# A change to a kernel

A Trainium2 kernel in raw Bass for eight cores. Each change is traced through the code before it is run; then its result is given, and at the end why.

## The inputs

From the reference program:

~~~python
D_MODEL = 1024
BATCH = 8
SEQ = 2048
DEPTH = 4
CTX_LEN = 256
GRID_W = 64
HEAD_DIM = 64
N_Q_HEADS = 8
N_KV_HEADS = 2
Q_PER_KV = N_Q_HEADS // N_KV_HEADS
ATTN_WIDTH = N_Q_HEADS * HEAD_DIM
KV_WIDTH = N_KV_HEADS * HEAD_DIM
POOL_WINDOWS = (2, 4, 8, 16)
N_POOL_GROUPS = len(POOL_WINDOWS)
POOL_WIDTH = D_MODEL - ATTN_WIDTH
POOL_GROUP_DIM = POOL_WIDTH // N_POOL_GROUPS
IN_WIDTH = ATTN_WIDTH + 2 * KV_WIDTH + POOL_WIDTH
MIX_WIDTH = ATTN_WIDTH + POOL_WIDTH
WINDOW = 128
Q_BLOCK = 128
ROPE_BASE = 10000.0
ROPE_FREQS = HEAD_DIM // 4
D_FF_DENSE = 2816
N_EXPERTS = 8
TOP_K = 2
D_FF_EXPERT = 3584
N_DENSE = (DEPTH + 1) // 2
N_MOE = DEPTH // 2
ALPHA = (2 * DEPTH) ** 0.25
BETA = (8 * DEPTH) ** -0.25
LN_EPS = 1e-6
NEG_INF = -1e30
kernel_name = "hybrid_pool_window_gqa_moe_dit"
def setup_inputs(seed: int = 0) -> dict:
    key = jax.random.key(seed)
    ks = jax.random.split(key, 24)
    nrm = jax.random.normal
    f32 = jnp.float32
    d = D_MODEL
    return {
        "x": nrm(ks[0], (BATCH, SEQ, d), f32),
        "c": nrm(ks[1], (BATCH, d), f32),
        "ctx": nrm(ks[2], (BATCH, CTX_LEN, d), f32),
        "c_ctx": nrm(ks[3], (d,), f32),
        "w_ada": nrm(ks[4], (DEPTH, d, 6 * d), f32) * (0.5 * d ** -0.5),
        "b_ada": nrm(ks[5], (DEPTH, 6 * d), f32) * 0.02,
        "w_in": nrm(ks[6], (DEPTH, d, IN_WIDTH), f32) * d ** -0.5,
        "w_pool": nrm(ks[7], (DEPTH, N_POOL_GROUPS, POOL_GROUP_DIM, POOL_GROUP_DIM), f32) * POOL_GROUP_DIM ** -0.5,
        "pool_scale": 1.0 + 0.02 * nrm(ks[8], (DEPTH, POOL_WIDTH), f32),
        "sink": 0.5 * nrm(ks[9], (DEPTH, N_Q_HEADS), f32),
        "w_out": nrm(ks[10], (DEPTH, MIX_WIDTH, d), f32) * (BETA * MIX_WIDTH ** -0.5),
        "ln_g": 1.0 + 0.02 * nrm(ks[11], (DEPTH, 2, d), f32),
        "ln_b": 0.02 * nrm(ks[12], (DEPTH, 2, d), f32),
        "dense_w1": nrm(ks[13], (N_DENSE, d, D_FF_DENSE), f32) * d ** -0.5,
        "dense_w3": nrm(ks[14], (N_DENSE, d, D_FF_DENSE), f32) * d ** -0.5,
        "dense_w2": nrm(ks[15], (N_DENSE, D_FF_DENSE, d), f32) * (BETA * D_FF_DENSE ** -0.5),
        "router": nrm(ks[16], (N_MOE, d, N_EXPERTS), f32) * d ** -0.5,
        "moe_w1": nrm(ks[17], (N_MOE, N_EXPERTS, d, D_FF_EXPERT), f32) * d ** -0.5,
        "moe_w3": nrm(ks[18], (N_MOE, N_EXPERTS, d, D_FF_EXPERT), f32) * d ** -0.5,
        "moe_w2": nrm(ks[19], (N_MOE, N_EXPERTS, D_FF_EXPERT, d), f32) * (BETA * D_FF_EXPERT ** -0.5),
    }
~~~

## The kernel

This version passes the check below. Parts that the changes do not touch are left out, as marked.

~~~python
import numpy as np
import ml_dtypes
from contextlib import ExitStack
from itertools import chain
import concourse.bass as bass
import concourse.mybir as mybir
from concourse.bass_utils import run_bass_kernel_spmd
F32 = mybir.dt.float32
BF16 = mybir.dt.bfloat16
I32 = mybir.dt.int32
U32 = mybir.dt.uint32
AF = mybir.ActivationFunctionType
ALU = mybir.AluOpType
AX = mybir.AxisListType
D = 1024
KC = 8
NLAT = 2048
NCTX = 256
T = NLAT + NCTX
DEPTH = 4
TGS = [(0, 512), (512, 512), (1024, 512), (1536, 512), (2048, 256)]
NTILE = T // 128
POOL_WINDOWS = (2, 4, 8, 16)
FC_DENSE = 22
FC_MOE = 28
NEXP = 8
ALPHA = (2 * DEPTH) ** 0.25
LN_EPS = 1e-6
# ... lines 29 to 35 stand in the diff
NRW = 6
NRX = 10
BASE = 16512
SBUF_END = 229344
STOP = None
FULLFILL = False
class Tok:
    __slots__ = ("key", "sem", "val", "clock")
    def __init__(self, key, sem, val, clock):
        self.key, self.sem, self.val, self.clock = key, sem, val, clock
class DSem:
    __slots__ = ("key", "sem", "cnt")
    def __init__(self, key, sem):
        self.key, self.sem, self.cnt = key, sem, 0
class Reg:
    __slots__ = ("name", "w", "r", "ds")
    def __init__(self, name, ds=None):
        self.name, self.w, self.r, self.ds = name, None, {}, ds
# ... lines 54 to 57 left out
def _emit(E, item, v=None):
    waits, fns, sem, inc = item
# ... lines 60 to 63 left out
    if isinstance(fns, dict):
        fns = fns[v]
    if callable(fns):
        fns = [fns]
# ... lines 68 to 70 left out
    if sem is not None:
        ins.then_inc(sem, inc)
class Sched:
# ... lines 74 to 80 left out
    def dsem(self, name):
        if name not in self.dsems:
            self.dsems[name] = DSem("d_" + name, self.es.enter_context(
                self.nc.semaphore("dsem_%s%s" % (self.tag, name))))
        return self.dsems[name]
    def _deps(self, E, R, W, skip=None):
# ... lines 87 to 101 left out
    def _waits(self, E, deps):
        out = {}
        for t in sorted(deps, key=lambda t: -t.val):
            if E.seen.get(t.key, 0) >= t.val:
                continue
            out[t.key] = (t.sem, t.val)
# ... lines 108 to 117 left out
    def op(self, en, fns, R=(), W=()):
        E = self.eng[en]
        waits = self._waits(E, self._deps(E, R, W))
        E.cnt += 1
        self._push(E, (waits, fns, E.sem, 1))
        clock = dict(E.seen)
        clock[E.name] = E.cnt
        t = Tok(E.name, E.sem, E.cnt, clock)
        for r in R:
            r.r[E.name] = t
        for w in W:
            w.w = t
            w.r = {}
        return t
    def raw(self, en, fns, R=()):
        E = self.eng[en]
        waits = self._waits(E, self._deps(E, R, ()))
        self._push(E, (waits, fns, None, 0))
    def dma(self, qn, fn, R=(), W=(), ds=None, batch=False):
        E = self.eng[qn]
        ds = ds if ds is not None else W[0].ds
        waits = self._waits(E, self._deps(E, R, W, ds.key if batch else None))
        ds.cnt += 16
        self._push(E, (waits, fn, ds.sem, 16))
        t = Tok(ds.key, ds.sem, ds.cnt, dict(E.seen))
        for r in R:
            r.r[t.key] = t
        for w in W:
            w.w = t
            w.r = {}
        return t
# ... lines 149 to 152 left out
    def all_seen(self):
        full = {E.name: E.cnt for E in self.eng.values()}
        full.update({d.key: d.cnt for d in self.dsems.values()})
        return full
class Buf:
    __slots__ = ("ap", "reg")
    def __init__(self, ap, reg):
        self.ap, self.reg = ap, reg
class Ring:
    def __init__(self, bufs):
        self.bufs, self.i = bufs, 0
    def next(self):
        b = self.bufs[self.i % len(self.bufs)]
        self.i += 1
        return b
# ... lines 168 to 170 left out
    def reg(self, lo, hi, name, ds=None):
# ... lines 172 to 192 left out
def MM(out, lhsT, rhs, st=True, sp=True):
    return lambda h: h.matmul(out, lhsT, rhs, start=st, stop=sp)
def TR(out, in_, ident):
    return lambda h: h.transpose(out, in_, ident)
def ACTF(out, in_, func, **kw):
    return lambda h: h.activation(out=out, in_=in_, func=func, **kw)
def TT(out, a, b, op):
    return lambda h: h.tensor_tensor(out=out, in0=a, in1=b, op=op)
def TS(out, a, s1, s2, op0, op1=None):
    if op1 is None:
        return lambda h: h.tensor_scalar(out=out, in0=a, scalar1=s1, scalar2=None, op0=op0)
    return lambda h: h.tensor_scalar(out=out, in0=a, scalar1=s1, scalar2=s2, op0=op0, op1=op1)
def STT(out, a, s, b, op0, op1):
    return lambda h: h.scalar_tensor_tensor(out=out, in0=a, scalar=s, in1=b, op0=op0, op1=op1)
def RED(out, in_, op, axis=None):
    return lambda h: h.tensor_reduce(out=out, in_=in_, axis=(axis or AX.X), op=op)
def RECIP(out, in_):
    return lambda h: h.reciprocal(out=out, in_=in_)
def COPY(out, in_):
    return lambda h: h.tensor_copy(out=out, in_=in_)
def MEMSET(ap, v):
    return lambda h: h.memset(ap, v)
# ... lines 215 to 218 left out
def DMA(out, in_, **kw):
    return lambda h: h.dma_start(out=out, in_=in_, **kw)
def run(gen):
    for _ in gen:
        pass
class Bufs:
    def __init__(self, items):
        self.free = [(0.0, n, b) for n, b in enumerate(items)]
        self.n = len(items)
class Ev:
    def __init__(self):
        self.t = None
def OP(*need):
    return ("op", need)
def ANY(*need):
    return ("any", need)
def GET(pool):
    return ("get", pool)
def WAIT(ev):
    return ("ev", ev)
def LAT(t):
    return ("lat", t)
SQRT, SILU = 0.301, 0.501
TABLE_OF = {SQRT: "sqrt", SILU: "silu"}
class Flow:
# ... lines 244 to 248 left out
    def put(self, pool, item):
        pool.free.append((self.t, pool.n, item))
        pool.n += 1
    def set(self, ev):
        ev.t = self.t
# ... lines 254 to 259 left out
    def run(self, gens):
        t0 = min(self.at["pe"], self.at["dve"])
        live = [[n, g, t0, None] for n, g in enumerate(gens)]
        for T in live:
            self._step(T, None)
        while live:
# ... lines 266 to 303 left out
            assert best is not None, "tasks wait for one another"
# ... lines 305 to 316 left out
def build():
# ... lines 318 to 320 left out
        return nc.dram_tensor(name, list(shape), dt, kind="ExternalInput").ap()
    def dscr(name, shape, dt=F32):
        return nc.dram_tensor(name, list(shape), dt, kind="Internal").ap()
    xin = din("xin", [T, D])
    cc_d = din("cc", [128, KC, 2])
    bada_d = din("bada", [2, DEPTH, 6 * D])
# ... lines 327 to 338 left out
    w_ada = din("w_adaT", [DEPTH, 12, 2, 128, 4 * 512])
# ... lines 340 to 350 left out
    MODD = dscr("MODD", [DEPTH, 6, 2, D])
    S = Sched(nc, es, "")
    AR = Arena()
# ... lines 354 to 359 left out
    def buf(name, shape, dt, off, dsn=None, ar=AR, sch=None):
        t, size = place(name, shape, dt, off)
        ds = (sch or S).dsem(dsn) if dsn else None
        r = ar.reg(off, off + size, name, ds) if ar is not None else Reg(name, ds)
        return Buf(t[:], r)
    def ring(name, n, shape, dt, off, dsn=None, ar=AR, sch=None):
        size = int(np.prod(shape[1:])) * (4 if dt in (F32, I32, U32) else 2)
        return Ring([buf(name, shape, dt, off + i * size, (dsn + str(i)) if dsn else None, ar, sch)
                     for i in range(n)])
    cpos = [0]
    def const(name, shape, dt):
        t, size = place(name, shape, dt, cpos[0])
        cpos[0] += (size + 31) // 32 * 32
        assert cpos[0] <= 10240
        return t[:]
    constR = Reg("const", S.dsem("const"))
    IDB = const("idb", [128, 128], BF16)
    IDF = const("idf", [128, 128], F32)
    MASK = const("mask", [128, 384], BF16)
    TRI = const("tri", [128, 256], BF16)
    EDGE = const("edge", [128, 64], F32)
    RC = const("rc", [128, 32], F32)
    PSC = const("psc", [128, DEPTH * 4], F32)
    SK = const("sk", [128, DEPTH * 8], F32)
    ROUT = const("rout", [128, 2 * KC * NEXP], F32)
    CC = const("cc", [128, KC, 2], F32)
    CCB = const("ccb", [128, KC, 2], BF16)
    MODC = const("modc", [128, DEPTH, 64], F32)
# ... lines 388 to 394 left out
    PT_ = const("ptmp", [128, 2, 6, NEXP], F32)
    DSTF = const("dstf", [128, 6, 2], F32)
    DST = [const("dst%d" % i, [128, 1], U32) for i in range(2 * NTILE)]
    GW = const("gw", [128, NTILE, 2], F32)
    CNT = const("cnt", [128, NEXP], F32)
    NIF = const("nif", [128, 2, NEXP, 4], F32)
# ... lines 401 to 406 stand in the diff
    ccR, lgR, m8R, rtR, dstR, gwR, cntR, niR = [Reg(n) for n in ("cc", "lg", "m8", "rt", "dst", "gw", "cnt", "ni")]
    modcR = [Reg("modc%d" % i) for i in range(DEPTH)]
    moddR = [[Reg("modd%d_%d" % (i, w)) for w in range(6)] for i in range(DEPTH)]
    bstR = Ring([Buf(BST[:, i], Reg("bst%d" % i)) for i in range(4)])
    SM = Ring([Buf(SMT[:, i], Reg("sm%d" % i)) for i in range(8)])
    HdR = [Reg("Hd%d" % i) for i in range(NTILE)]
    O_VEC, O_A, O_Z, O_HL, O_XN, O_DYN = 10240, 26624, 63488, 79872, 96256, 102400
    O_RW, O_TMP = 181248, 205824
    VEC = [buf("vec%d" % i, [128, D], F32, O_VEC + i * 4096, "vec%d" % i) for i in range(4)]
    At, _ = place("A", [128, KC, T], BF16, O_A)
    At = At[:]
    Ar = [[AR.reg(O_A + k * T * 2 + i * 256, O_A + k * T * 2 + (i + 1) * 256, "A%d_%d" % (k, i))
           for i in range(NTILE)] for k in range(KC)]
    def new_A_regs():
        for k in range(KC):
            for i in range(NTILE):
                lo = O_A + k * T * 2 + i * 256
                Ar[k][i] = AR.reg(lo, lo + 256, "A%d_%d" % (k, i))
    def a_regs(ks, t0, n):
        return [Ar[k][i] for k in ks for i in range(t0 // 128, (t0 + n) // 128)]
# ... lines 427 to 430 left out
    PSB = es.enter_context(nc.psum_tensor("PSB", [128, 4096], F32))
    BK = [Buf(PSB[:, i * 512:(i + 1) * 512], Reg("bk%d" % i)) for i in range(8)]
    PR = Ring(BK[:6])
    PR8 = Ring(BK)
    TRB = (BK[6], BK[7])
    first = True
    for dst, src in ((CC, cc_d), (IDB, idb_d), (IDF, idf_d), (MASK, mask_d), (TRI, tri_d), (EDGE, edge_d),
                     (RC, rc_d), (PSC, psc_d), (SK, sink_d), (ROUT, rout_d)):
# ... lines 439 to 444 stand in the diff
                buf("bad", [128, 512], F32, O_TMP + 4096, "bad"))
    def ada_load(B, l, c):
        wb = B[0].next()
        for hf in range(2):
            S.dma("pool", DMA(wb.ap[:, hf * 4:(hf + 1) * 4, :].rearrange("p k n -> p (k n)"), w_ada[l, c, hf]),
                  W=[wb.reg], batch=True)
        return wb
    def ada_step(B, l, c, wb, PR):
        which, half = c // 2, c % 2
        bad = B[2]
        S.dma("sp", DMA(bad.ap[0:2, :], bada_d[:, l, c * 512:(c + 1) * 512]), W=[bad.reg])
        pb = PR.next()
        S.op("pe", [MM(pb.ap[0:2, :], CCB[:, k, :], wb.ap[:, k, :], k == 0, k == KC - 1) for k in range(KC)],
             R=[wb.reg, ccR], W=[pb.reg])
        rw = B[1].next()
        if which in (1, 4):
# ... lines 461 to 464 left out
        if which in (0, 1, 3, 4):
            wi = (0, 1, 3, 4).index(which)
# ... lines 467 to 477 left out
    def ada_gen(items, pr):
        B = ada_bufs()
        loads = []
        n = len(items)
        for j in range(min(3, n)):
            loads.append(ada_load(B, *items[j]))
        for j in range(n):
            ada_step(B, items[j][0], items[j][1], loads[j], pr)
            if j + 3 < n:
                loads.append(ada_load(B, *items[j + 3]))
            yield
# ... lines 489 to 492 left out
        last = (l == DEPTH - 1 and sub == 1)
        which = 2 if sub == 0 else 5
# ... lines 495 to 503 left out
    F = Flow()
# ... lines 505 to 508 left out
        for hf in range(2):
# ... lines 510 to 519 left out
    class Bnd:
        def __init__(self, l, sub, src, nxt, P, route=None, start=None):
# ... lines 522 to 644 left out
        def route_tile(self, i, s, z, zp, mv):
# ... lines 646 to 678 left out
            F.put(P["XF"], xf)
            yield OP(("dve", 0.2))
            S.op("dve", COPY(LG[:, i, :], lb.ap[:, 0:NEXP]), R=[lb.reg], W=[lgR])
            F.put(P["LG"], lb)
            rt["xb"][i] = xb
            F.set(self.done[i])
# ... lines 685 to 691 stand in the diff
        src = zt.ap.unsqueeze(1).to_broadcast([128, 3, D])
        for e in range(NEXP):
# ... lines 694 to 700 stand in the diff
        toks = [old.w] if old.w is not None else []
        for k, t in old.r.items():
            toks.extend(t if k == "*" else [t])
        base.r["*"] = toks
        new.r["*"] = []
        XY[which] = new
# ... lines 707 to 719 left out
        P = z_rings()
# ... lines 721 to 744 left out
        for kk in range(2):
# ... lines 746 to 758 left out
        for kk in range(2):
# ... lines 760 to 806 left out
        items, E.cap = E.cap, outer
# ... lines 808 to 822 left out
    def moe_prefetch(S_, l, n_ar):
        RW = ring("rw", NRW, [128, 2, KC, 128], BF16, O_RW, "rw", n_ar, S_)
# ... lines 825 to 830 left out
    def moe_pass(S_, p, l, XdR, n_ar, pre=None):
# ... lines 832 to 836 left out
        E, ESP = S_.eng["pe"], S_.eng["sp"]
# ... lines 838 to 840 left out
        aet, _ = place("ae", [128, KC, CAP], BF16, 137216)
# ... lines 842 to 845 left out
        AEr = [Reg("ae%d" % g, S_.dsem("ae%d" % g)) for g in range(3)]
# ... lines 847 to 850 left out
        G = [mk("g", [128, CAP], BF16, o) for o in goff]
# ... lines 852 to 986 left out
        st = {"l": l, "i": l // 2, "W2": [], "n13": 3 * FC_DENSE}
# ... lines 988 to 1018 left out
        for ev in need:
# ... lines 1020 to 1024 left out
        wb = st["wb"][j]
        t0 = g * 768 + sub * 384
# ... lines 1027 to 1046 left out
        for hf in range(2):
# ... lines 1048 to 1052 left out
        for ev in evs:
# ... lines 1054 to 1058 left out
    def mixer_weights(l, st=None):
        st = {} if st is None else st
# ... lines 1061 to 1065 left out
        return st
    def mixer_alloc(st):
        l = st["l"]
        for j in range(12, 17):
            st["W"].append(buf("win", [128, KC, 128], BF16, 102400 + (j - 12) * 2048, "wuv"))
            S.dma("pool", DMA(st["W"][j].ap.rearrange("p k n -> p (k n)"), w_inx[l, j]), W=[st["W"][j].reg], batch=True)
# ... lines 1072 to 1078 stand in the diff
        st["TMP"] = Bufs([(tm[0], tm[1])])
    def in_proj_tasks(st, P, ready):
        l = st["l"]
        last = (l == DEPTH - 1)
        out = []
        for g in range(len(TGS)):
            t0, n = TGS[g]
# ... lines 1086 to 1091 left out
        return out
    def in_proj_unit(st, P, g, c, need):
        for ev in need:
            yield WAIT(ev)
        yield WAIT(st["ready"])
        t0, n = TGS[g]
# ... lines 1098 to 1104 stand in the diff
                    for k in range(KC)], R=st["wqkR"] + ar, W=[pa.reg])
        if g == 4:
            yield OP(("act", 0.4))
            S.op("act", ACTF(dst.ap, pa.ap[:, :n], AF.Copy, scale=qs), R=[pa.reg], W=[dst.reg])
            F.put(P["G1"], (pa, pb))
            return
# ... lines 1111 to 1121 left out
    def v_unit(st, P, i, need):
        for ev in need:
            yield WAIT(ev)
        yield WAIT(st["ready"])
        pb, p2 = yield GET(P["G1"])
        yield OP(("pe", 0.5))
# ... lines 1128 to 1311 stand in the diff
        for j in range(4):
            S.dma("pool", DMA(st["WO"][j].ap, w_out[l, j * 256:(j + 1) * 256, :].rearrange("(a p) n -> p a n", p=128)),
                  W=[st["WO"][j].reg], batch=True)
    def out_proj(st, i, bs):
        for hf in range(2):
            S.op("pe", [MM(bs[hf].ap, At[:, k, i * 128:(i + 1) * 128],
# ... lines 1318 to 1324 left out
    run(ada_gen([(0, c) for c in range(4)], PR))
    rest = [(0, c) for c in range(4, 12)] + [(1, c) for c in range(12)]
    mx = mixer_weights(0)
# ... lines 1328 to 1330 left out
    P = psum_pools(z_rings(), 0, 2, 2)
    bnd = Bnd(0, 0, None, (0, 0), P)
    tiles = bnd.tasks(range(NTILE))
    F.run(tiles + in_proj_tasks(mx, P, bnd.done))
    for l in range(DEPTH):
        last = (l == DEPTH - 1)
        moe = l % 2 == 1
# ... lines 1338 to 1355 stand in the diff
        op = ("psum", lambda i, bs, mx=mx: out_proj(mx, i, bs), 3.6, lambda i: [])
        if not moe:
            P = psum_pools(z_rings(), 0, 3, 1)
            P["OP"] = P["G1"]
            ff = dense_begin(l)
            b0 = Bnd(l, 0, op, (l, 1), P)
            t0 = b0.tasks(range(nt))
            free, vec, fin = Ev(), Ev(), Ev()
# ... lines 1364 to 1368 left out
            tasks = list(t0)
# ... lines 1370 to 1385 left out
            mx = nx
        else:
# ... lines 1388 to 1390 left out
            tasks = b0.tasks(range(nt))
# ... lines 1392 to 1395 left out
                before = after
            F.run(tasks)
            route_end(rt)
            YdR = moe_pass(S, 0, l, rt["XdR"], AR, pre)
            overflow(l, rt["XdR"])
            VEC[:] = [buf("vec%d" % j, [128, D], F32, O_VEC + j * 4096, "vec%d" % j) for j in range(4)]
            vec_loads(l, 1)
            new_A_regs()
            P = psum_pools(z_rings(), 0, 2, 2)
            GA = ring("ga", 2, [128, D], F32, 144896, "ga").bufs
            GB = ring("gb", 2, [128, D], F32, 153088, "gb").bufs
            P["GA"] = Bufs([(GA[0], GB[0]), (GA[1], GB[1])])
            def gather(i, y2, YdR=YdR):
                for kk, b in enumerate(y2):
                    dst = DST[2 * i + kk]
                    S.dma("pool", lambda h, b=b, dst=dst: h.indirect_dma_start(
                        out=b.ap, out_offset=None, in_=Yd, in_offset=bass.IndirectOffsetOnAxis(dst, 0)),
                        R=[YdR, dstR], W=[b.reg])
                return y2
            if not last:
                mx = mixer_weights(l + 1)
# ... lines 1417 to 1420 left out
                tiles = bnd.tasks(range(nt))
# ... lines 1422 to 1425 left out
    for d in S.dsems.values():
        if d.key.startswith("d_z"):
            S.eng["sp"].h.wait_ge(d.sem, d.cnt)
# ... lines 1429 to 1431 left out
def _host_consts():
# ... lines 1433 to 1437 left out
    for p in range(128):
        d = p % 64
        blk = d // 16
        pos = row if blk < 2 else col
        ang = pos * freqs[d % 16]
        tabs[p, 0] = np.cos(ang)
        tabs[p, 1] = np.sin(ang) * (-1.0 if blk % 2 == 0 else 1.0)
# ... lines 1445 to 1452 stand in the diff
        for tt in range(hw):
            edge[:, gi, 0, tt] = 1.0 / (tt + hw)
        for ii in range(hw - 1):
            edge[:, gi, 1, ii] = 1.0 / (w - 1 - ii)
    tri = np.zeros((128, 256), np.float32)
    tri[:, 0:128] = (qi < j).astype(np.float32)
# ... lines 1459 to 1464 left out
    return dict(
        tabs=tabs,
        mask=mask.astype(ml_dtypes.bfloat16),
# ... lines 1468 to 1471 left out
        edge=edge.reshape(128, 64),
# ... lines 1473 to 1482 left out
    for kvg in range(2):
# ... lines 1484 to 1488 left out
    c_ = np.ascontiguousarray
# ... lines 1490 to 1500 left out
    wi = f(inp["w_in"])[:, :, _win_cols()].reshape(DEPTH, KC, 128, 17, 128)
# ... lines 1502 to 1526 left out
~~~

## The check

Each version is built for the chip and then run in the instruction-level simulator with its race detector on. The run must end, and the outputs must be finite and agree with the reference within bounds. A version can fail by a data race, a semaphore race, a deadlock, NaN or inf, wrong values, a read of memory that it has not written, or a refusal by the build. The simulator fills memory that was never written with NaN and refuses most reads of bytes that still belong to an earlier tile.

## Change 1, to the kernel above

~~~diff
--- before.py
+++ after.py
@@ -29,7 +29,7 @@
 LP = 2336
 ULAT = 8
 UCTX = 2072
-MASKNEG = -240000.0
+MASKBIG = 240000.0
 CAP = 1152
 REGION = 2 * CAP
 EGROUPS = [(0, 384), (384, 512), (896, 256)]
@@ -401,6 +401,7 @@
     NI = const("ni", [128, 2, NEXP, 4], I32)
     FLF = const("flf", [128, 2], F32)
     FLI = const("fli", [128, 2], I32)
+    NEG1 = const("neg1", [128, 128], F32)
     BST = const("bst", [128, 4, 12], F32)
     MV = const("mv", [128, 8, 4], F32)
     SMT = const("small", [128, 8, 4], F32)
@@ -439,6 +440,8 @@
         S.dma("sp", DMA(dst, src), W=[constR], batch=True)
     for b in BK:
         S.op("dve", MEMSET(b.ap, 0.0), W=[b.reg])
+    neg1R = Reg("neg1")
+    S.op("pool", MEMSET(NEG1, -1.0), W=[neg1R])
     S.op("act", ACTF(CCB, CC, AF.Silu), R=[constR], W=[ccR])
     def ada_bufs():
         return (ring("wa", 3, [128, KC, 512], BF16, O_RW, "wa"), ring("rows", 2, [128, 512], F32, O_TMP, "rows"),
@@ -685,7 +688,7 @@
     XY = {"x": Reg("Xd"), "y": Reg("Yd")}
     def fill_rows(which):
         dt = BF16 if which == "x" else F32
-        zt = buf("zero", [128, D], dt, O_XN, "zero")
+        zt = buf("zero", [128, D], dt, 102400, "zero")
         S.op("pool", MEMSET(zt.ap, 0.0), W=[zt.reg])
         lo, hi = (0, CAP if not FULLFILL else REGION) if which == "x" else (0, REGION)
         dst = Xd if which == "x" else Yd
@@ -694,7 +697,8 @@
             for r in range(e * REGION + lo, e * REGION + hi, 384):
                 S.dma("sp", DMA(dst[r:r + 384, :].rearrange("(j p) d -> p j d", p=128), src),
                       R=[zt.reg], W=[XY[which]], ds=zt.reg.ds, batch=True)
-                yield
+                yield LAT(5.0)
+                yield OP(("sp", 0.1))
     def epoch(which, name):
         old = XY[which]
         base, new = Reg(name + "b"), Reg(name)
@@ -1072,7 +1076,10 @@
         st["wuvR"] = [w.reg for w in st["W"][12:]]
         st["Q"] = [[buf("Q", [128, n], BF16, 112640 + c * T * 2 + t0 * 2) for t0, n in TGS] for c in range(4)]
         st["K"] = [[buf("K", [128, n], BF16, 131072 + c * T * 2 + t0 * 2) for t0, n in TGS] for c in range(2)]
-        st["V"] = [buf("V", [128, 128], BF16, 140288 + i * 256) for i in range(NTILE)]
+        st["VT"] = buf("V", [128, NTILE, 130], BF16, 140288)
+        st["V"] = [Buf(st["VT"].ap[:, i, :], Reg("V%d" % i)) for i in range(NTILE)]
+        ones = st["VT"].ap.rearrange("p t (g d) -> p (t g) d", g=2)[:, :, 64:65]
+        S.op("pool", MEMSET(ones, 1.0), W=[st["VT"].reg] + [v.reg for v in st["V"]])
         st["TAB"] = buf("TAB", [128, 2, NLAT], F32, 163584, "tab")
         S.dma("sp", DMA(st["TAB"].ap, tabs_d), W=[st["TAB"].reg])
         tm = ring("tmp", 2, [128, 512], F32, O_TMP).bufs
@@ -1098,7 +1105,7 @@
         W, TAB = st["W"], st["TAB"]
         ar = a_regs(range(KC), t0, n)
         dst = st["Q"][c][g] if c < 4 else st["K"][c - 4][g]
-        qs = 0.125 if c < 4 else 1.0
+        qs = -0.125 if c < 4 else 1.0
         pa, pb = yield GET(P["G1"])
         yield OP(("pe", 1.9 if g < 4 else 1.0))
         S.op("pe", [MM(pa.ap[:, :n], W[c].ap[:, k, :], At[:, k, t0:t0 + n], k == 0, k == KC - 1)
@@ -1128,184 +1135,306 @@
         S.op("pe", [MM(pb.ap[:, 0:128], At[:, k, i * 128:(i + 1) * 128], st["W"][16].ap[:, k, :], k == 0, k == KC - 1)
                     for k in range(KC)], R=st["wuvR"] + [Ar[k][i] for k in range(KC)], W=[pb.reg])
         yield OP(("act", 0.3))
-        S.op("act", ACTF(st["V"][i].ap, pb.ap[:, 0:128], AF.Copy), R=[pb.reg], W=[st["V"][i].reg])
+        S.op("act", ACTF(st["V"][i].ap.rearrange("p (g d) -> p g d", g=2)[:, :, 0:64],
+                         pb.ap[:, 0:128].rearrange("p (g d) -> p g d", g=2), AF.Copy),
+             R=[pb.reg, st["VT"].reg], W=[st["V"][i].reg])
         F.put(P["G1"], (pb, p2))
-    def pool_run(st):
+    def ada_tasks(items, P):
+        B = ada_bufs()
+        P["WA"] = Bufs(B[0].bufs)
+        return [ada_task(B, l, c, P) for l, c in items]
+    def ada_task(B, l, c, P):
+        which, half = c // 2, c % 2
+        bad = B[2]
+        wb = yield GET(P["WA"])
+        yield OP(("pool", 1.1))
+        for hf in range(2):
+            S.dma("pool", DMA(wb.ap[:, hf * 4:(hf + 1) * 4, :].rearrange("p k n -> p (k n)"), w_ada[l, c, hf]),
+                  W=[wb.reg], batch=True)
+        yield LAT(14.0)
+        b = yield GET(P["X"])
+        yield OP(("pe", 2.6))
+        S.dma("sp", DMA(bad.ap[0:2, :], bada_d[:, l, c * 512:(c + 1) * 512]), W=[bad.reg])
+        S.op("pe", [MM(b.ap[0:2, :], CCB[:, k, :], wb.ap[:, k, :], k == 0, k == KC - 1) for k in range(KC)],
+             R=[wb.reg, ccR], W=[b.reg])
+        F.put(P["WA"], wb)
+        rw = B[1].next()
+        yield LAT(1.0)
+        yield OP(("dve", 0.65))
+        if which in (1, 4):
+            S.op("dve", STT(rw.ap[0:2, :], b.ap[0:2, :], 1.0, bad.ap[0:2, :], ALU.add, ALU.add),
+                 R=[b.reg, bad.reg], W=[rw.reg])
+        else:
+            S.op("dve", TT(rw.ap[0:2, :], b.ap[0:2, :], bad.ap[0:2, :], ALU.add), R=[b.reg, bad.reg], W=[rw.reg])
+        if which >= 2:
+            S.dma("sp", DMA(MODD[l, which, :, half * 512:(half + 1) * 512], rw.ap[0:2, :]),
+                  R=[rw.reg], W=[moddR[l][which]] if half == 0 else [], ds=rw.reg.ds)
+            t = rw.reg.r[rw.reg.ds.key]
+            moddR[l][which].r.setdefault("*", [])
+            moddR[l][which].r["*"] = moddR[l][which].r["*"] + [t]
+        if which in (0, 1, 3, 4):
+            wi = (0, 1, 3, 4).index(which)
+            yield OP(("pe", 0.4))
+            S.op("pe", [MM(b.ap[:, j * 2:j * 2 + 2], rw.ap[0:2, j * 128:(j + 1) * 128], IDF[0:2, 0:2])
+                        for j in range(4)], R=[rw.reg, constR], W=[b.reg])
+            o = wi * 16 + half * 8
+            yield OP(("dve", 0.2))
+            S.op("dve", COPY(MODC[:, l, o:o + 8], b.ap[:, 0:8]), R=[b.reg], W=[modcR[l]])
+        F.put(P["X"], b)
+    def mixer_tasks(st, ada, fill):
         l = st["l"]
         last = (l == DEPTH - 1)
-        GO = range(4) if last else range(5)
+        nqb = 16 if last else NTILE
+        ngo = 4 if last else 5
+        P = {"SC": Bufs([(BK[0], BK[1]), (BK[2], BK[3])]), "PT": Bufs([BK[4], BK[5]]),
+             "OB": Bufs([BK[6]]), "X": Bufs([BK[7]])}
+        o = 145472
+        P["P"] = Bufs([buf("p", [128, 640], BF16, o + j * 1280) for j in range(4)])
+        P["PS"] = Bufs([buf("pt", [128, 640], BF16, o + (4 + j) * 1280) for j in range(5)])
+        o += 9 * 1280
+        P["ON"] = Bufs([buf("on", [128, 512], BF16, o + j * 1024) for j in range(4)])
+        o += 4096
+        gsm = [buf("gs", [128, 16], F32, o + j * 64) for j in range(6)]
+        gmr = [[Reg("gm%d_%d" % (j, k)) for k in range(4)] for j in range(6)]
+        for j in range(6):
+            for r in gmr[j]:
+                r.r["*"] = list(gsm[j].reg.r.get("*", []))
+        ev = {"u": [Ev() for _ in range(5)], "ug": [Ev() for _ in range(4)], "d": [Ev() for _ in range(4)],
+              "qb": [Ev() for _ in range(NTILE)]}
+        ucount = [0] * 4
+        Us = [buf("U", [128, LP], F32, O_Z + j * 9344) for j in range(4)]
+        Sw = buf("Sw", [128, LP], F32, O_VEC)
+        Dd = buf("Dd", [128, T], BF16, O_VEC + 9344)
+        WPt = buf("wp", [128, 4, 128], BF16, O_VEC + 13952, "wp")
+        TMPS = buf("edge", [128, 32], F32, O_VEC + 14976)
         LPE = (ULAT + NLAT + 8) if last else LP
         seqs = ((ULAT, 0, NLAT),) if last else ((ULAT, 0, NLAT), (UCTX, NLAT, NCTX))
         pads = ((0, ULAT), (ULAT + NLAT, LPE)) if last else ((0, ULAT), (ULAT + NLAT, UCTX), (UCTX + NCTX, LP))
-        Us = [buf("U", [128, LP], F32, 144896), buf("U", [128, LP], F32, 154240)]
-        U2 = buf("U", [128, LP], F32, 163584)
-        U3 = buf("U", [128, LP], F32, 195200)
-        Us += [U2, U3]
-        Dd = buf("Dd", [128, T], BF16, O_RW)
-        Sw = buf("Sw", [128, LP], F32, O_RW + 4608)
-        WPt = buf("wp", [128, 4, 128], BF16, 172928, "wp")
-        TMPS = buf("edge", [128, 32], F32, 174080)
         S.dma("pool", DMA(WPt.ap, w_pool[l].rearrange("g d e -> d g e")), W=[WPt.reg])
-        def proj(gi):
-            Up = Us[gi]
+        UR = [[Reg("u%d_%d" % (gi, g)) for g in range(5)] for gi in range(4)]
+        for gi in range(4):
             for lo, hi in pads:
-                S.op("dve", MEMSET(Up.ap[:, lo:hi], 0.0), W=[Up.reg])
-            for g in GO:
-                t0, n = TGS[g]
-                pb = PR.next()
-                S.op("pe", [MM(pb.ap[:, :n], st["W"][12 + gi].ap[:, k, :], At[:, k, t0:t0 + n], k == 0, k == KC - 1)
-                            for k in range(KC)], R=st["wuvR"] + a_regs(range(KC), t0, n), W=[pb.reg])
-                u0 = ULAT + t0 if g < 4 else UCTX
-                S.op("act", ACTF(Up.ap[:, u0:u0 + n], pb.ap[:, :n], AF.Copy), R=[pb.reg], W=[Up.reg])
-        def diff(gi):
-            w = POOL_WINDOWS[gi]
-            hw = w // 2
-            Up = Us[gi]
-            S.op("dve", TT(Sw.ap[:, 0:LPE - 1], Up.ap[:, 0:LPE - 1], Up.ap[:, 1:LPE], ALU.add), R=[Up.reg], W=[Sw.reg])
-            sh, ext = 2, LPE - 1
-            while sh < w:
-                ext -= sh
-                S.op("dve", TT(Sw.ap[:, 0:ext], Sw.ap[:, 0:ext], Sw.ap[:, sh:sh + ext], ALU.add), R=[Sw.reg], W=[Sw.reg])
-                sh *= 2
-            for bu, bd, n in seqs:
-                S.op("dve", STT(Dd.ap[:, bd:bd + n], Sw.ap[:, bu - hw:bu - hw + n], 1.0 / w,
-                                Up.ap[:, bu:bu + n], ALU.mult, ALU.subtract), R=[Sw.reg, Up.reg], W=[Dd.reg])
-                e0 = (gi * 2 + 0) * 8
-                S.op("dve", TT(TMPS.ap[:, 0:hw], Sw.ap[:, bu - hw:bu], EDGE[:, e0:e0 + hw], ALU.mult),
-                     R=[Sw.reg, constR], W=[TMPS.reg])
-                S.op("dve", TT(Dd.ap[:, bd:bd + hw], TMPS.ap[:, 0:hw], Up.ap[:, bu:bu + hw], ALU.subtract),
-                     R=[TMPS.reg, Up.reg], W=[Dd.reg])
-                if hw > 1:
-                    e1 = (gi * 2 + 1) * 8
-                    c0 = n - hw + 1
-                    S.op("dve", TT(TMPS.ap[:, 8:8 + hw - 1], Sw.ap[:, bu + c0 - hw:bu + n - hw],
-                                   EDGE[:, e1:e1 + hw - 1], ALU.mult), R=[Sw.reg, constR], W=[TMPS.reg])
-                    S.op("dve", TT(Dd.ap[:, bd + c0:bd + n], TMPS.ap[:, 8:8 + hw - 1], Up.ap[:, bu + c0:bu + n],
-                                   ALU.subtract), R=[TMPS.reg, Up.reg], W=[Dd.reg])
-        def mix(gi):
-            for g in GO:
-                t0, n = TGS[g]
-                pb = PR.next()
-                S.op("pe", MM(pb.ap[:, :n], WPt.ap[:, gi, :], Dd.ap[:, t0:t0 + n]), R=[WPt.reg, Dd.reg], W=[pb.reg])
-                S.op("act", ACTF(At[:, 4 + gi, t0:t0 + n], pb.ap[:, :n], AF.Identity,
-                                 scale=PSC[:, l * 4 + gi:l * 4 + gi + 1]), R=[pb.reg, constR], W=a_regs([4 + gi], t0, n))
-        for gi in range(4):
-            proj(gi)
-        for gi in range(4):
-            diff(gi)
-            mix(gi)
-    def attention(st, side=None, every=6):
-        l = st["l"]
-        last = (l == DEPTH - 1)
-        nqb = 16 if last else NTILE
-        Q, K, V = st["Q"], st["K"], st["V"]
-        PF = [buf("pf", [128, 640], F32, 144896 + j * 2560) for j in range(2)]
-        PN = [buf("pn", [128, 640], BF16, 150016 + j * 1280) for j in range(3)]
-        PTs = [buf("pt", [128, 640], BF16, 153856 + j * 1280) for j in range(3)]
-        SC = [(PSB[:, j * 1024:(j + 1) * 1024], [BK[2 * j].reg, BK[2 * j + 1].reg]) for j in range(2)]
-        PTP = [BK[4], BK[5]]
-        OB = [BK[6], BK[7]]
-        pairs = [(lc, qb, hh) for lc in range(4) for qb in range(nqb) for hh in range(2)]
-        info = {}
-        def kcols(kb):
-            return K[0]
-        def kap(kvg, p0, a, b):
-            out = []
-            while a < b:
-                g = min(a // 512, 4)
-                t0, n = TGS[g]
-                e = min(b, t0 + n)
-                out.append((K[kvg][g].ap[p0:p0 + 64, a - t0:e - t0], K[kvg][g].reg, a, e))
-                a = e
-            return out
-        def stage1(pi):
-            lc, qb, hh = pairs[pi]
-            kvg = lc // 2
-            head = lc * 2 + hh
-            p0 = hh * 64
-            sc, scr = SC[pi % 2]
+                S.op("pool", MEMSET(Us[gi].ap[:, lo:hi], 0.0), W=[Us[gi].reg])
+            for r in UR[gi]:
+                r.w = Us[gi].reg.w
+                r.r["*"] = list(Us[gi].reg.r.get("*", []))
+        def u_unit(g, h):
+            t0, n = TGS[g]
+            sc = yield GET(P["SC"])
+            u0 = ULAT + t0 if g < 4 else UCTX
+            yield OP(("pe", 3.7 if g < 4 else 1.9))
+            for q in range(2):
+                gi = 2 * h + q
+                S.op("pe", [MM(sc[q].ap[:, :n], st["W"][12 + gi].ap[:, k, :], At[:, k, t0:t0 + n], k == 0, k == KC - 1)
+                            for k in range(KC)], R=st["wuvR"] + a_regs(range(KC), t0, n), W=[sc[q].reg])
+            if h == 1:
+                F.set(ev["u"][g])
+            for q in range(2):
+                gi = 2 * h + q
+                e = yield ANY(("act", 0.56), ("dve", 0.62))
+                dst = Us[gi].ap[:, u0:u0 + n]
+                S.op(e, ACTF(dst, sc[q].ap[:, :n], AF.Copy) if e == "act" else COPY(dst, sc[q].ap[:, :n]),
+                     R=[sc[q].reg], W=[UR[gi][g]])
+                ucount[gi] += 1
+                if ucount[gi] == ngo:
+                    F.set(ev["ug"][gi])
+            F.put(P["SC"], sc)
+        def pool_diff():
+            for gi in range(4):
+                w = POOL_WINDOWS[gi]
+                hw = w // 2
+                Up = Us[gi]
+                ur = [Up.reg] + UR[gi]
+                yield WAIT(ev["ug"][gi])
+                yield OP(("pool", 5.4))
+                S.op("pool", TT(Sw.ap[:, 0:LPE - 1], Up.ap[:, 0:LPE - 1], Up.ap[:, 1:LPE], ALU.add), R=ur, W=[Sw.reg])
+                sh, ext = 2, LPE - 1
+                while sh < w:
+                    ext -= sh
+                    yield OP(("pool", 5.4))
+                    S.op("pool", TT(Sw.ap[:, 0:ext], Sw.ap[:, 0:ext], Sw.ap[:, sh:sh + ext], ALU.add),
+                         R=[Sw.reg], W=[Sw.reg])
+                    sh *= 2
+                yield OP(("dve", 2.8))
+                for bu, bd, n in seqs:
+                    S.op("dve", STT(Dd.ap[:, bd:bd + n], Sw.ap[:, bu - hw:bu - hw + n], 1.0 / w,
+                                    Up.ap[:, bu:bu + n], ALU.mult, ALU.subtract), R=[Sw.reg] + ur, W=[Dd.reg])
+                yield OP(("pool", 1.5))
+                for bu, bd, n in seqs:
+                    e0 = (gi * 2 + 0) * 8
+                    S.op("pool", TT(TMPS.ap[:, 0:hw], Sw.ap[:, bu - hw:bu], EDGE[:, e0:e0 + hw], ALU.mult),
+                         R=[Sw.reg, constR], W=[TMPS.reg])
+                    S.op("pool", TT(Dd.ap[:, bd:bd + hw], TMPS.ap[:, 0:hw], Up.ap[:, bu:bu + hw], ALU.subtract),
+                         R=[TMPS.reg] + ur, W=[Dd.reg])
+                    if hw > 1:
+                        e1 = (gi * 2 + 1) * 8
+                        c0 = n - hw + 1
+                        S.op("pool", TT(TMPS.ap[:, 8:8 + hw - 1], Sw.ap[:, bu + c0 - hw:bu + n - hw],
+                                        EDGE[:, e1:e1 + hw - 1], ALU.mult), R=[Sw.reg, constR], W=[TMPS.reg])
+                        S.op("pool", TT(Dd.ap[:, bd + c0:bd + n], TMPS.ap[:, 8:8 + hw - 1], Up.ap[:, bu + c0:bu + n],
+                                        ALU.subtract), R=[TMPS.reg] + ur, W=[Dd.reg])
+                for e_ in ev["u"][:ngo]:
+                    yield WAIT(e_)
+                for g in range(ngo):
+                    t0, n = TGS[g]
+                    b = yield GET(P["X"])
+                    yield OP(("pe", 0.4))
+                    S.op("pe", MM(b.ap[:, :n], WPt.ap[:, gi, :], Dd.ap[:, t0:t0 + n]), R=[WPt.reg, Dd.reg], W=[b.reg])
+                    yield OP(("act", 0.56))
+                    S.op("act", ACTF(At[:, 4 + gi, t0:t0 + n], b.ap[:, :n], AF.Identity,
+                                     scale=PSC[:, l * 4 + gi:l * 4 + gi + 1]), R=[b.reg, constR],
+                         W=a_regs([4 + gi], t0, n))
+                    F.put(P["X"], b)
+                F.set(ev["d"][gi])
+        groups = {}
+        def blocks(qb):
+            if qb >= 16:
+                return []
+            return list(range(max(qb - 1, 0), min(qb + 1, 15) + 1))
+        def pair(qb, kvg, j):
+            G = groups[qb, kvg]
+            head = kvg * 4 + j
+            lc, p0 = head // 2, (head % 2) * 64
             gq = min(qb // 4, 4)
-            t0 = TGS[gq][0]
-            Qb = Q[lc][gq]
-            Qh = Qb.ap[p0:p0 + 64, qb * 128 - t0:(qb + 1) * 128 - t0]
-            if qb >= 16:
-                kb0, kb1, nb = 0, -1, 0
-            else:
-                kb0, kb1 = max(qb - 1, 0), min(qb + 1, 15)
-                nb = (kb1 - kb0 + 1) * 128
-            lo = 512 - nb
-            fns, kregs = [], []
+            Qb = st["Q"][lc][gq]
+            q0 = qb * 128 - TGS[gq][0]
+            Qh = Qb.ap[p0:p0 + 64, q0:q0 + 128]
+            kb = blocks(qb)
+            nb = len(kb) * 128
+            nk, lo = nb + 256, 512 - nb
+            tiles = kb + [16, 17]
+            gs, gm = gsm[G["i"]], gmr[G["i"]][j]
+            sc = yield GET(P["SC"])
+            yield OP(("pe", 0.75))
+            sap = PSB[:, 0:1024] if sc[0] is BK[0] else PSB[:, 1024:2048]
+            fns, regs = [], [Qb.reg, constR, neg1R]
             if nb:
                 mm_ = []
-                if kb0 == qb - 1:
+                if kb[0] == qb - 1:
                     mm_.append((lo, 0))
-                if kb1 == qb + 1:
+                if kb[-1] == qb + 1:
                     mm_.append((512 - 128, 256))
-                segs = kap(kvg, p0, kb0 * 128, (kb1 + 1) * 128)
-                for ii, (kk, kr, a, b) in enumerate(segs):
-                    o = lo + a - kb0 * 128
-                    fns.append(MM(sc[:, o:o + b - a], Qh, kk, ii == 0, False))
-                    kregs.append(kr)
+                a, end, first = kb[0] * 128, (kb[-1] + 1) * 128, True
+                while a < end:
+                    g = a // 512
+                    e_ = min(end, (g + 1) * 512)
+                    Kb = st["K"][kvg][g]
+                    oc = lo + a - kb[0] * 128
+                    fns.append(MM(sap[:, oc:oc + e_ - a], Qh, Kb.ap[p0:p0 + 64, a - g * 512:e_ - g * 512], first, False))
+                    regs.append(Kb.reg)
+                    a, first = e_, False
                 for ii, (c_, mo) in enumerate(mm_):
-                    fns.append(MM(sc[:, c_:c_ + 128], IDB, MASK[:, mo:mo + 128], False, ii == len(mm_) - 1))
-            fns.append(MM(sc[:, 512:768], Qh, K[kvg][4].ap[p0:p0 + 64, :], True, True))
-            kregs.append(K[kvg][4].reg)
-            S.op("pe", fns, R=[Qb.reg, constR] + kregs, W=scr)
-            sm = SM.next()
-            skh = SK[:, l * 8 + head:l * 8 + head + 1]
-            nk = nb + 256
-            S.op("dve", RED(sm.ap[:, 0:1], sc[:, lo:768], ALU.max), R=scr, W=[sm.reg])
-            S.op("dve", TS(sm.ap[:, 1:2], sm.ap[:, 0:1], skh, -1.0, ALU.max, ALU.mult), R=[sm.reg, constR], W=[sm.reg])
-            pf = PF[pi % 2]
-            S.op("act", ACTF(pf.ap[:, 0:nk], sc[:, lo:768], AF.Exp, bias=sm.ap[:, 1:2], accum_out=sm.ap[:, 2:3]),
-                 R=scr + [sm.reg], W=[pf.reg, sm.reg])
-            sm2 = SM.next()
-            S.op("act", ACTF(sm2.ap[:, 0:1], skh, AF.Exp, bias=sm.ap[:, 1:2]), R=[sm.reg, constR], W=[sm2.reg])
-            info[pi] = (nk, nb, kb0, kb1, sm, sm2)
-        def stage1b(pi):
-            nk, nb, kb0, kb1, sm, sm2 = info[pi]
-            pf = PF[pi % 2]
-            S.op("dve", TT(sm2.ap[:, 1:2], sm2.ap[:, 0:1], sm.ap[:, 2:3], ALU.add), R=[sm.reg, sm2.reg], W=[sm2.reg])
-            S.op("dve", RECIP(sm2.ap[:, 3:4], sm2.ap[:, 1:2]), R=[sm2.reg], W=[sm2.reg])
-            pn = PN[pi % 3]
-            S.op("dve", TS(pn.ap[:, 0:nk], pf.ap[:, 0:nk], sm2.ap[:, 3:4], None, ALU.mult),
-                 R=[pf.reg, sm2.reg], W=[pn.reg])
-        def stage2(pi):
-            nk, nb, kb0, kb1 = info[pi][:4]
-            pn, ptp, pt = PN[pi % 3], PTP[pi % 2], PTs[pi % 3]
-            pv = ptp.ap.bitcast(BF16)
-            S.op("pe", [TR(pv[:, jb * 128:(jb + 1) * 128], pn.ap[:, jb * 128:(jb + 1) * 128], IDB)
-                        for jb in range(nk // 128)], R=[pn.reg, constR], W=[ptp.reg])
-            S.op("act", ACTF(pt.ap[:, 0:nk], pv[:, 0:nk], AF.Copy), R=[ptp.reg], W=[pt.reg])
-        def stage3(pi):
-            lc, qb, hh = pairs[pi]
-            kvg = lc // 2
-            nk, nb, kb0, kb1 = info[pi][:4]
-            p0 = hh * 64
-            pt = PTs[pi % 3]
-            ob = OB[(pi // 2) % 2]
-            tiles = (list(range(kb0, kb1 + 1)) if nb else []) + [16, 17]
-            S.op("pe", [MM(ob.ap[p0:p0 + 64, 0:128], V[tiles[jb]].ap[:, kvg * 64:(kvg + 1) * 64],
-                           pt.ap[:, jb * 128:(jb + 1) * 128], jb == 0, jb == len(tiles) - 1)
+                    fns.append(MM(sap[:, c_:c_ + 128], IDB, MASK[:, mo:mo + 128], False, ii == len(mm_) - 1))
+            fns.append(MM(sap[:, 512:768], Qh, st["K"][kvg][4].ap[p0:p0 + 64, :]))
+            regs.append(st["K"][kvg][4].reg)
+            sk = l * 8 + head
+            fns.append(MM(sap[:, 768:769], NEG1[0:1, :], SK[0:1, sk:sk + 1]))
+            S.op("pe", fns, R=regs, W=[b.reg for b in sc])
+            yield OP(("dve", 0.78))
+            S.op("dve", RED(gs.ap[:, j:j + 1], sap[:, lo:769], ALU.min), R=[b.reg for b in sc], W=[gm])
+            G["m"] += 1
+            if G["m"] == 4:
+                F.set(G["mev"])
+            pb = yield GET(P["P"])
+            yield OP(("act", 0.78))
+            S.op("act", ACTF(pb.ap[:, 0:nk], sap[:, lo:768], AF.Exp, bias=gs.ap[:, j:j + 1], scale=-1.0),
+                 R=[b.reg for b in sc] + [gm], W=[pb.reg])
+            F.put(P["SC"], sc)
+            tb = yield GET(P["PT"])
+            yield OP(("pe", 0.42))
+            tv = tb.ap.bitcast(BF16)
+            S.op("pe", [TR(tv[:, jb * 128:(jb + 1) * 128], pb.ap[:, jb * 128:(jb + 1) * 128], IDB)
+                        for jb in range(nk // 128)], R=[pb.reg, constR], W=[tb.reg])
+            F.put(P["P"], pb)
+            ps = yield GET(P["PS"])
+            e = yield ANY(("act", 0.7), ("dve", 0.7))
+            S.op(e, ACTF(ps.ap[:, 0:nk], tv[:, 0:nk], AF.Copy) if e == "act" else COPY(ps.ap[:, 0:nk], tv[:, 0:nk]),
+                 R=[tb.reg], W=[ps.reg])
+            F.put(P["PT"], tb)
+            if j == 0:
+                G["ob"] = yield GET(P["OB"])
+                F.set(G["oev"])
+            else:
+                yield WAIT(G["oev"])
+            ob = G["ob"]
+            yield OP(("pe", 0.42))
+            S.op("pe", [MM(ob.ap[:, j * 65:(j + 1) * 65], ps.ap[:, jb * 128:(jb + 1) * 128],
+                           st["V"][tiles[jb]].ap[:, kvg * 65:(kvg + 1) * 65], jb == 0, jb == len(tiles) - 1)
                         for jb in range(len(tiles))],
-                 R=[pt.reg] + [V[i].reg for i in tiles], W=[ob.reg])
-            if hh == 1:
-                S.op("act", ACTF(At[:, lc, qb * 128:(qb + 1) * 128], ob.ap[:, 0:128], AF.Copy),
-                     R=[ob.reg], W=[Ar[lc][qb]])
-        n = len(pairs)
-        for step in range(n + 3):
-            if step < n:
-                stage1(step)
-            if 0 <= step - 1 < n:
-                stage1b(step - 1)
-            if 0 <= step - 2 < n:
-                stage2(step - 2)
-            if 0 <= step - 3 < n:
-                stage3(step - 3)
-            if side is not None and step % every == every - 1:
-                next(side, None)
-        if side is not None:
-            run(side)
+                 R=[ps.reg, st["VT"].reg] + [st["V"][i].reg for i in tiles], W=[ob.reg])
+            F.put(P["PS"], ps)
+            G["n"] += 1
+            if G["n"] == 4:
+                F.set(G["ev"])
+        def group(qb, kvg):
+            G = groups[qb, kvg]
+            gs, gm = gsm[G["i"]], gmr[G["i"]]
+            sk = l * 8 + kvg * 4
+            yield WAIT(G["mev"])
+            yield OP(("dve", 0.2))
+            S.op("dve", TT(gs.ap[:, 4:8], gs.ap[:, 0:4], SK[:, sk:sk + 4], ALU.add), R=gm + [constR], W=[gs.reg])
+            yield OP(("act", 0.25))
+            S.op("act", ACTF(gs.ap[:, 8:12], gs.ap[:, 4:8], AF.Exp), R=[gs.reg], W=[gs.reg])
+            yield WAIT(G["ev"])
+            if kvg == 0:
+                groups[qb]["on"] = yield GET(P["ON"])
+                F.set(groups[qb]["ev"])
+            else:
+                yield WAIT(groups[qb]["ev"])
+            on, ob = groups[qb]["on"], G["ob"]
+            yield OP(("dve", 1.0))
+            ov = ob.ap[:, 0:260].rearrange("p (h d) -> p h d", h=4)
+            S.op("dve", TT(gs.ap[:, 12:16], ov[:, :, 64], gs.ap[:, 8:12], ALU.add), R=[ob.reg, gs.reg], W=[gs.reg])
+            S.op("dve", RECIP(gs.ap[:, 12:16], gs.ap[:, 12:16]), R=[gs.reg], W=[gs.reg])
+            S.op("dve", TT(on.ap[:, kvg * 256:(kvg + 1) * 256].rearrange("p (h d) -> p h d", h=4), ov[:, :, 0:64],
+                           gs.ap[:, 12:16].unsqueeze(2).to_broadcast([128, 4, 64]), ALU.mult),
+                 R=[ob.reg, gs.reg], W=[on.reg])
+            F.put(P["OB"], ob)
+            groups[qb]["n"] += 1
+            if groups[qb]["n"] < 2:
+                return
+            yield WAIT(ev["u"][min(qb // 4, 4)])
+            b = yield GET(P["X"])
+            yield OP(("pe", 0.35))
+            bv = b.ap.bitcast(BF16)
+            S.op("pe", [TR(bv[:, c * 128:(c + 1) * 128], on.ap[:, c * 128:(c + 1) * 128], IDB) for c in range(4)],
+                 R=[on.reg, constR], W=[b.reg])
+            F.put(P["ON"], on)
+            e = yield ANY(("act", 0.56), ("dve", 0.6))
+            dst = At[:, 0:4, qb * 128:(qb + 1) * 128]
+            sv = bv[:, 0:512].rearrange("p (c n) -> p c n", c=4)
+            S.op(e, ACTF(dst, sv, AF.Copy) if e == "act" else COPY(dst, sv), R=[b.reg], W=[Ar[c][qb] for c in range(4)])
+            F.put(P["X"], b)
+            F.set(ev["qb"][qb])
+        def filler():
+            for e_ in ev["u"][:ngo]:
+                yield WAIT(e_)
+            yield OP(("sp", 0.1))
+            yield from fill_rows(fill)
+        units = [u_unit(g, h) for g in range(ngo) for h in range(2)]
+        order = list(range(nqb)) if last else [16, 17] + list(range(16))
+        tasks = units[0:2]
+        nu = 2
+        i = 0
+        for qb in order:
+            groups[qb] = {"n": 0, "ev": Ev()}
+            for kvg in range(2):
+                groups[qb, kvg] = {"i": i % 6, "m": 0, "n": 0, "mev": Ev(), "ev": Ev(), "oev": Ev()}
+                i += 1
+                tasks.append(group(qb, kvg))
+                for j in range(4):
+                    tasks.append(pair(qb, kvg, j))
+                    if j in (1, 3) and nu < len(units):
+                        tasks.append(units[nu])
+                        nu += 1
+        if nu < len(units):
+            tasks += units[nu:]
+        tasks.append(pool_diff())
+        if ada:
+            tasks += ada_tasks(ada, P)
+        if fill is not None:
+            tasks.append(filler())
+        return tasks
     def wout_load(st):
         l = st["l"]
         st["WO"] = [buf("wout", [128, 2, D], BF16, 163584 + j * 4096, "wout") for j in range(4)]
@@ -1338,18 +1467,13 @@
         nt = 16 if last else NTILE
         if STOP == "proj":
             return nc
-        pool_run(mx)
         wout_load(mx)
-        AB = Ring(BK[4:6])
+        ada, fill = [], None
         if l == 0:
-            side = chain(ada_gen(rest, AB), fill_rows("x"))
-        elif l == 1:
-            side = chain(ada_gen([(2, c) for c in range(12)], AB), fill_rows("y"))
-        elif l == 2:
-            side = ada_gen([(3, c) for c in range(12)], AB)
-        else:
-            side = None
-        attention(mx, side, 6 if l == 0 else 8)
+            ada, fill = rest, "x"
+        elif l < DEPTH - 1:
+            ada, fill = [(l + 1, c) for c in range(12)], ("y" if l == 1 else None)
+        F.run(mixer_tasks(mx, ada, fill))
         if STOP == "attn":
             return nc
         vec_loads(l, 0)
@@ -1445,8 +1569,8 @@
     qi = np.arange(128)[:, None]
     j = np.arange(128)[None, :]
     mask = np.zeros((128, 384), np.float32)
-    mask[:, 0:128] = np.where(j >= qi, 0.0, MASKNEG)
-    mask[:, 256:384] = np.where(j <= qi, 0.0, MASKNEG)
+    mask[:, 0:128] = np.where(j >= qi, 0.0, MASKBIG)
+    mask[:, 256:384] = np.where(j <= qi, 0.0, MASKBIG)
     edge = np.zeros((128, 4, 2, 8), np.float32)
     for gi, w in enumerate(POOL_WINDOWS):
         hw = w // 2
~~~

### Trace

1. The hunks in order.
 - `MASKNEG` becomes `MASKBIG` = +240000.
 - A const `NEG1` [128,128] F32 (512 bytes) is added, and Pool sets it to -1.0 under `neg1R`.
 - The zero tile of `fill_rows` moves from `O_XN` (96256) to 102400. Its generator now yields Flow items.
 - V becomes one tile [128, 18, 130] BF16 at 140288. Columns 64 and 129 of each row block are set to one by a Pool memset in `mixer_alloc`.
 - Q is scaled by -0.125.
 - `v_unit` writes 64 + 64 strided columns.
 - `pool_run` and `attention` are replaced by `mixer_tasks`, with new buffers at 145472 and up, U at `O_Z`, and Sw, Dd, wp and edge at `O_VEC`.
 - The layer loop calls `F.run(mixer_tasks(...))`, and the mask constants change sign.

2. Signs. The scores are -qk/8 and masked places get +240000. `RED(... ALU.min)` over `lo:769` includes column 768, which is `NEG1[0:1,:]`ᵀ·SK = -sink. The minimum m is therefore -max(s, sink). `Exp` with scale -1 and bias m gives exp(s - max). `TT(gs 4:8, gs 0:4 + SK)` followed by Exp gives exp(sink - max). Masked places give exp(-240000 + ...) = 0. The arithmetic closes.

3. PSUM groups. Column 768 lies in the pair's second bank with 512:768. Its matmul uses the default start, and so clears bits only after the previous group is complete, with no later accumulation there. The first bank holds the local scores: `first` starts it and the mask matmuls add. When K splits at a 512 boundary, for example qb=4 with keys 384..768, the second segment has start False onto clear bits and overwrites. OB takes four heads of 65 columns, 260 in all, in one bank. The four pairs may issue in another order, but each one's matmuls are one `S.op`, so no two groups are open together. This closes.

4. NEG1 space. The printed consts sum to about 7584 bytes, and lines 388 to 394 hide the rest. The limit is 10240, so the total cannot be formed. Lines 244 to 248, which decide whether Flow knows "sp" and "pool", are left out too.

5. Zero tile at 102400. It overlies W[12..16], 102400 to 112640. `filler` waits for every `ev["u"]` before `fill_rows` makes the buffer through the arena, so the new Reg is created after the last PE readers are recorded. This closes.

6. New mixer buffers. 145472 + 9·1280 = 156992, + 4096 = 161088, + 6·64 = 161472, below WO at 163584. U spans 63488 to 100864, below 102400. Sw spans 10240 to 19584, Dd ends at 24192, wp spans 24192 to 25216, and edge ends at 25344, below A at 26624. The sizes fit.

7. What else owns `O_VEC`? `VEC` is four buffers at 10240, 14336, 18432 and 22528, made once before the loop and again only after `moe_pass` by `VEC[:] = [buf(...)]`. Can a `VEC` Reg know of Sw, Dd, wp and edge? In this code a new arena Reg inherits from older ones (`gsm[j].reg.r.get("*")` is read that way). After a MoE pass the code makes `VEC` and the A regs anew, because old Reg objects gain nothing. After `F.run(mixer_tasks(...))` comes `vec_loads(l, 0)` with no new `VEC` printed. Its DMAs then wait on the old readers of `VEC` and on MODD, not on the Pool adds in Sw or the PE reads of Dd. Lines 495 to 503, the body of the loads, are left out. A rebinding inside them would close this, though the explicit rebinding before `vec_loads(l, 1)` speaks against it.

8. Could other waits order it? For l = 0, 1, 2 the `ada_task` row stores on SP wait on DVE, and late ones may carry DVE ticks after Pool's diff. For l = 3, `ada` is empty and `fill` is None, so nothing in the printed mixer tasks uses SP. If the loads go out on SP, they find only old tokens: the DMA may write bytes 10240 to 26624 while Pool, DVE and PE use Sw, Dd and wp. That is an unordered pair on memory.

9. V's new size. 18·260 = 4680 bytes, so V ends at 144968. The old V ended at 144896. `GA = ring("ga", 2, [128, D], F32, 144896, "ga")` starts there, so 72 bytes overlap. V[17] starts at 140288 + 17·260 = 144708, and its column 129 is at 144966, inside GA[0] (upper half of fp32 column 17). Its columns 94..128 lie in GA[0] too.

10. Are the two live together? After layer 1's MoE the order is: GA and GB made, `mx = mixer_weights(l + 1)`, left-out lines, then `bnd.tasks`, whose tiles use `P["GA"]` by way of `gather`. The projections of layer 2 follow `bnd.done` in the same way as at the start of the kernel. The exact place of `mixer_alloc` is in left-out lines, but the old layout, with V ending on the byte where GA begins, serves buffers live together. If the allocation comes before the tiles, Pool runs the ones memset and then the pool queue issues the gather into GA[0], with `R=[YdR, dstR], W=[b.reg]`. `b.reg` was made before V's Reg and never receives the memset's token.

11. Does the shared Pool queue order memset and gather? A DMA's writes run on the SDMA engines, and the Trainium skill's page on DMA gives the completion semaphore as the ordering an author has. For Pool its GPSIMD page says that completion gates whatever waits on the instruction's semaphore and does not hold back the next Pool instruction. No such wait is made here, so this is a write-write race. Even in order, the gather overwrites the one at column 129 for `kvg` 1. Row 17 is a context tile read by every query, so heads 4 to 7 of layer 2 divide by wrong sums.

12. V's data columns. `v_unit` 17 waits for tile 17, and tile 16 is probably GA[0]'s last user, so that write is likely ordered by the chain. The memset is the bad access.

13. `on`, `gs` and the `gm` regs. The column writes of `gs` 0..3 go through `gm`. The next group on the same slot, six groups later, writes `gm` with deps on the `gm` readers, which are the group's TT and the Exp. Columns 4 and up go through `gs.reg`. These accesses close.

14. Weighing. Two overlaps carry no dependency: `VEC` against Sw and Dd, and GA[0] against V[17]. Both appear to a race detector as unordered accesses, ahead of any comparison of outputs. The forecast is a failure by data race.

Verdict before the run: it fails with a data race (chance of passing: 7 in 100).

### Result

The version failed with a data race.

~~~text
RaceCondition: Single-core race (core 0)
WRITE(vec0_68_110) without proper synchronization with prior op READ(Sw_310_13846) which is Pool instruction #307, but this WRITE is only synchronized with Pool instructions through #297. The current op is SDMA packets on HWDGE queue of SP (qSPDynamicHW) engines 0,1,2,3,4,5,6,7,8,9,10,11,12,13,14,15 (#242 on engine 0).
Prior Instruction I-15920 :  PL TensorTensor out=[dt.float32@Sw_310_13846_set:[[2336, 128], [1, 2333]]] in=[dt.float32@Sw_310_13846_set:[[2336, 128], [1, 2333]], dt.float32@Sw_310_13846_set+2:[[2336, 128], [1, 2333]]] op=AluOpType.add  update:S[sem_pool]++1
Current Instruction I-18248 :  SP DMACopy out=[dt.float32@vec0_68_110_set:[[1024, 128], [1, 1024]]] in=[dt.float32@MODD_set+16384:[[0, 128], [1, 1024]]] queue=qSPDynamicHW mode=Copy oob_is_err=True cce_op=AluOpType.bypass single_packet=False ant_dge_precooked=True  update:S[dsem_vec0]+=16
~~~

## Trying a fix

Step 7 found it: `VEC` lacks the readers of `Sw`. The SP load of vec0 reaches Pool #297 only, the add is #307. A repair must remake `VEC` before `vec_loads(l, 0)`, and move GA and GB past V's end, 144968 (steps 9 and 10).

~~~diff
--- before.py
+++ after.py
@@ -1477,4 +1477,5 @@
         if STOP == "attn":
             return nc
+        VEC[:] = [buf("vec%d" % j, [128, D], F32, O_VEC + j * 4096, "vec%d" % j) for j in range(4)]
         vec_loads(l, 0)
         op = ("psum", lambda i, bs, mx=mx: out_proj(mx, i, bs), 3.6, lambda i: [])
@@ -1527,6 +1528,6 @@
             new_A_regs()
             P = psum_pools(z_rings(), 0, 2, 2)
-            GA = ring("ga", 2, [128, D], F32, 144896, "ga").bufs
-            GB = ring("gb", 2, [128, D], F32, 153088, "gb").bufs
+            GA = ring("ga", 2, [128, D], F32, 145024, "ga").bufs
+            GB = ring("gb", 2, [128, D], F32, 153216, "gb").bufs
             P["GA"] = Bufs([(GA[0], GB[0]), (GA[1], GB[1])])
             def gather(i, y2, YdR=YdR):
~~~

The new `VEC` regs should inherit the last accesses of Sw, Dd, wp and edge, because all mixer tasks are recorded by then. GA now spans 145024 to 153216 and GB ends at 161408, below TAB at 163584; a left-out buffer in the extra 128 bytes is possible but unlikely. The greater risk is a later fault that the first one hid, in the left-out dense layout or the order of the ada stores. A pass is somewhat more likely than not. Chance of passing: 62 in 100.

The patched version passed the check.

The run confirms that remaking `VEC` cures the race; the patched version was not run on a chip. The loads now wait for accesses of the scratch bytes, so the change's layout stays and only the overlap of those loads with the scratch is given up. Moving `GA` and `GB` removes the shared 72 bytes, but no run tested that hunk alone. That the bytes up to 161408 are free rests on left-out lines, and so does the inheritance by the new `VEC` regs (lines 172 to 192). The try's "must" is too strong: any ordering of the loads after the scratch's accesses would do, and no message calls for moving `GA` and `GB`.

## Why change 1 failed

The rule is the message's: a write must be synchronized with the earlier read, here a read through another Reg on the same bytes. Before the change `Sw`, `Dd` and the edge scratch lay at `O_RW` and from 144896 up, so nothing printed in the mixer touched `O_VEC`. A chip is exposed too: the Trainium skill's architecture page calls unsynced concurrent access to the same memory a real hazard. Not run on a chip.

The trace in hindsight. The forecast was right, and step 7 decided it. One detail of step 5 is false: the zero tile takes 2048 bytes per partition in BF16 or 4096 in F32, so from 102400 it covers W[12] alone or W[12] and W[13], not W[12..16]. The result settles the doubt in step 7 about the left-out load body (no rebinding there that cures it) and in step 8 about SP: the loads go out on SP. The `MODD` offset 16384 = 12288 + 4096 is layer 1, `which` 2, so the row stores did not order that layer. Step 9's arithmetic holds: 140288 + 4680 = 144968, 72 bytes past 144896. Steps 10 to 12, and the second overlap that step 14 states flatly, rest on the unseen place of `mixer_alloc`, and step 12 also on a guess about `GA[0]`. Step 5 rests on the unseen arena and `Flow` code. The second overlap is absent from the patched version, where `GA` starts at 145024. No message shows that it would have fired.

To carry over. When a change moves scratch onto bytes of buffers whose Reg objects were made earlier, check that the next use of those buffers is ordered after the scratch's accesses, here by rebuilding them through the arena; and when a tile grows, check its end against the start of every neighbour in use while it lives.
